# A change to a kernel

A Trainium2 kernel in raw Bass. Each change is traced through the code before it is run; then its result is given, and at the end why.

## The inputs

From the reference program:

~~~python
D_MODEL = 2048
BATCH = 1
SEQ = 128
DEPTH = 1
DEC_BATCH = 1
DEC_SEQ = 512
PAST_LEN = 128
GRID_W = 64
N_HEADS = 12
HEAD_DIM = 128
D_ATTN = N_HEADS * HEAD_DIM
D_SSM = 512
SSM_GROUP = 16
N_GROUPS = D_SSM // SSM_GROUP
STATE_DIM = 64
D_MIX = D_ATTN + D_SSM
D_IN = 3 * D_ATTN + D_SSM
WIN_H = 8
WIN_W = 16
Q_COL_BLOCK = 16
K_COL_BLOCK = 32
N_COL_BLOCKS = GRID_W // Q_COL_BLOCK
CTX_Q_BLOCK = 128
N_EXPERTS = 16
EXPERT_FF = 1024
CAPACITY_FACTOR = 2
EPS = 1e-6
NEG_INF = -1e30
kernel_name = "hymba_natten_s5_ec_diffusion_step"
~~~

The reference program's inputs, by name, type and shape:

~~~text
x_prompt: float32 [1, 128, 2048]
x_sample: float32 [1, 512, 2048]
cache_k: float32 [1, 1, 128, 12, 128]
cache_v: float32 [1, 1, 128, 12, 128]
state_ssm_re: float32 [1, 1, 2, 32, 64]
state_ssm_im: float32 [1, 1, 2, 32, 64]
c: float32 [1, 2048]
c_ctx: float32 [2048]
w_ada: float32 [1, 2048, 12288]
b_ada: float32 [1, 12288]
norm1_g: float32 [1, 2048]
norm2_g: float32 [1, 2048]
w_in: float32 [1, 2048, 5120]
q_norm_g: float32 [1, 128]
k_norm_g: float32 [1, 128]
rel_pos_bias: float32 [1, 12, 15, 31]
ssm_a_re: float32 [1, 2, 32, 64]
ssm_a_im: float32 [1, 2, 32, 64]
ssm_log_dt: float32 [1, 2, 32]
ssm_b_re: float32 [1, 2, 32, 64, 16]
ssm_b_im: float32 [1, 2, 32, 64, 16]
ssm_c_re: float32 [1, 2, 32, 16, 64]
ssm_c_im: float32 [1, 2, 32, 16, 64]
ssm_d: float32 [1, 512]
w_glu: float32 [1, 512, 512]
b_glu: float32 [1, 512]
w_out: float32 [1, 2048, 2048]
w_router: float32 [1, 2048, 16]
w_expert_gate: float32 [1, 16, 2048, 1024]
w_expert_up: float32 [1, 16, 2048, 1024]
w_expert_down: float32 [1, 16, 1024, 2048]
~~~

## The kernel

This version passes the check below. Parts that the changes do not touch are left out, as marked.

~~~python
from contextlib import ExitStack, contextmanager
import math
import numpy as np
import concourse.bass as bass
from concourse import mybir
F32 = mybir.dt.float32
U32 = mybir.dt.uint32
ALU = mybir.AluOpType
ACT = mybir.ActivationFunctionType
AX = mybir.AxisListType.X
P = 128
D = 2048
KT = D // P
N_CTX = 128
N_LAT = 512
# ... lines 16 to 18 left out
ROWS = N_LAT // GRID_W
HEADS = 12
# ... lines 21 to 26 left out
EXPERTS = 16
FF = 1024
CAP_L = 2 * N_LAT // EXPERTS
CAP_C = 2 * N_CTX // EXPERTS
SLOTS = CAP_L + CAP_C
# ... lines 32 to 37 left out
BANK = 512
ADA_RING = 4
ADA_PIECES = 16
KEY_START = [0, 64, 192, 256]
# ... lines 42 to 44 left out
START = 12
RING_SLOTS = 8
NEAR = 4
class Chain:
    def __init__(self, eng, sem):
        self.eng, self.sem, self.base, self.k = eng, sem, 0, 0
    def mark(self, ins):
        ins.then_inc(self.sem, 1)
        self.k += 1
    def wait(self):
        self.eng.wait_ge(self.sem, self.base + self.k)
    def link(self, ins):
        self.mark(ins)
        self.wait()
    @contextmanager
    def body(self, i, per):
        start, self.base, self.k = self.base + self.k, self.base + self.k + i * per, 0
        yield
        assert self.k == per, (self.k, per)
        self.base, self.k = start, 0
    def passed(self, n):
        self.base = self.base + n
def trunk_step(nc, t, out):
    ctx = ExitStack()
    with ctx:
# ... lines 70 to 74 left out
        def free_sem(name, start=START):
# ... lines 76 to 78 left out
        def apart(eng):
            eng.sem_inc(s_steps, 1)
        mod_d = nc.dram_tensor("mod_rows", (2, 6 * D), F32, kind="Internal").ap()
        u_d = nc.dram_tensor("u_rows", (TOK, D_SSM), F32, kind="Internal").ap()
        k_d = nc.dram_tensor("k_lags", (4, SSM_C, 8, 240), F32, kind="Internal").ap()
        h2_d = nc.dram_tensor("h2_rows", (TOK, D), F32, kind="Internal").ap()
        PS = ctx.enter_context(nc.psum_tensor("PS", [P, 8 * BANK], F32))
        def bank(b, n=BANK, at=0):
            return PS[:, b * BANK + at:b * BANK + at + n]
# ... lines 88 to 113 left out
        def take(n, parts=P):
            a = used[0]
            used[0] += n
            assert used[0] <= 31240, used[0]
            return work[0:parts, a:a + n]
# ... lines 119 to 121 left out
        Xs, Y, Ys = [take(1024).rearrange("p (g c) -> p g c", c=SSM_C) for _ in range(3)]
        D9, I9 = [take(576).rearrange("p (g j) -> p g j", j=9) for _ in range(2)]
        Df, If, c8, S8, mag8, H0, mh0 = [take(64) for _ in range(7)]
        sources_end = used[0]
        w_ada_ring = [take(4096).rearrange("p (k n) -> p k n", k=8) for _ in range(ADA_RING)]
        cT_wide = take(KT * 32).rearrange("p (k m) -> p k m", m=32)
        ada_rows = [take(BANK) for _ in range(2)]
        r_are, r_aim = [take(64, 64) for _ in range(2)]
# ... lines 130 to 135 left out
        x_rows = [mixT_[:, i * D:(i + 1) * D] for i in range(TT)]
        x_junk = work[:, 22 * P:22 * P + D]
# ... lines 138 to 143 left out
        A1, A2 = [take(2560) for _ in range(2)]
        BT = take(2048).rearrange("p (e n) -> p e n", e=16)
        W = take(16 * 144).rearrange("p (d i j c) -> p d i j c", d=2, i=8, j=9)
# ... lines 147 to 151 left out
        U, Ur = [take(640).rearrange("p (i n) -> p i n", i=8) for _ in range(2)]
# ... lines 153 to 156 left out
        u_stage = [take(BANK) for _ in range(2)]
        ring_at = used[0]
        NW = 5
        w_chunk = [take(1024) for _ in range(NW)]
# ... lines 161 to 163 left out
        fin_rows = [take(64, 64) for _ in range(2)]
# ... lines 165 to 172 left out
        late_ring = [take(4096).rearrange("p (k n) -> p k n", k=8) for _ in range(2)]
# ... lines 174 to 176 left out
        biasm = [take(768).rearrange("p (v n) -> p v n", v=3) for _ in range(2)]
        qT = [take(TOK) for _ in range(2)]
        kT = [take(TOK) for _ in range(2)]
        sq = [take(TOK) for _ in range(2)]
        kc_in = [take(128) for _ in range(2)]
        kcT = [take(128) for _ in range(2)]
        vc = [take(128) for _ in range(2)]
        knat = [take(128) for _ in range(2)]
        probs = [take(448) for _ in range(2)]
# ... lines 186 to 190 left out
        b_late = [take(512, 2) for _ in range(2)]
        row_late = [take(512, 2) for _ in range(2)]
        assert used[0] <= 12880
        at(0)
        w_out_ring = [take(8192).rearrange("p (k n) -> p k n", k=MIX_T) for _ in range(2)]
        x1 = hT_[:, :].rearrange("p (t d) -> p t d", t=TT)
        scale2 = take(2 * D).rearrange("p (c n) -> p c n", c=2)
        shift2 = take(2 * D).rearrange("p (c n) -> p c n", c=2)
        norm2 = take(D)
# ... lines 200 to 203 left out
        affT = take(TOK, 16)
        top_v = take(SLOTS, 16)
        top_i = take(SLOTS, 16).bitcast(U32)
        top_a = take(2 * SLOTS, 16).bitcast(U32)
        top_f = take(SLOTS, 16)
        at(7 * 4096)
        gate1.append(take(1024).rearrange("p (c n) -> p c n", c=2))
        gated = [take(512) for _ in range(2)]
        w_r = take(256).rearrange("p (k e) -> p k e", k=KT)
        aff = take(TT * 16).rearrange("p (t e) -> p t e", t=TT)
        stat = take(40).rearrange("p (t n) -> p t n", t=TT)
        h2 = [work[:, i * D:(i + 1) * D] for i in range(2)]
        def h2T(tt, b):
            first = 4 * b if b < 3 else HEADS + 1
            return mixT_[:, first * TOK:(first + 4) * TOK].rearrange("p (k t) -> p k t", k=4)[:, :, tt * P:(tt + 1) * P]
        junk = mixT_[:, HEADS * TOK:HEADS * TOK + BANK]
        ssq = take(TT * 4).rearrange("p (t n) -> p t n", t=TT)
        slot_gate = take(16, SLOTS)
        slot_row = take(16, SLOTS).bitcast(U32)
        row_from = [take(1, CAP_L).bitcast(U32) for _ in range(2)]
# ... lines 224 to 229 stand in the diff
        xs = [mixT_[:, D * (1 + i):D * (2 + i)] for i in range(2)]
        y_e = [mixT_[0:SLOTS, D * (3 + i):D * (4 + i)] for i in range(2)]
        xsT = [hT_[:, i * 1280:(i + 1) * 1280].rearrange("p (k s) -> p k s", k=KT) for i in range(2)]
        act_g = hT_[:, 2560:2560 + 8 * SLOTS]
        actT = [hT_[:, 3200 + i * 640:3840 + i * 640].rearrange("p (k s) -> p k s", k=8) for i in range(2)]
        s_xsum = sem("s_xsum")
        s_ssum = sem("s_ssum")
        s_nroot = sem("s_nroot")
        s_steps = sem("s_steps")
        s_const = sem("s_const")
        s_small = sem("s_small")
        s_bload = sem("s_bload")
        s_xa = sem("s_xa")
        s_xb = sem("s_xb")
        s_xn = sem("s_xn")
        s_xt = sem("s_xt")
        s_xev = sem("s_xev")
        s_xevd = sem("s_xevd")
        s_pt = sem("s_pt")
        s_pcol = sem("s_pcol")
# ... lines 250 to 349 left out
        s_slot = sem("s_slot")
# ... lines 351 to 353 left out
        s_row_to = sem("s_row_to")
        s_gath = [sem(f"s_gath{i}") for i in range(2)]
        s_xsT = sem("s_xsT")
        s_xsev = sem("s_xsev")
        s_used = free_sem("s_used")
        s_sg = sem("s_sg")
        s_hh = free_sem("s_hh")
        s_ye = free_sem("s_ye")
        s_scat = sem("s_scat")
        s_added = free_sem("s_added")
        s_xss = sem("s_xss")
        s_fin = sem("s_fin")
        s_dve = sem("s_dve")
        s_pool = sem("s_pool")
        y_out, new_k, new_v, st_re, st_im = (out[n] for n in ("y", "new_k", "new_v", "st_re", "st_im"))
        w_in_v = t["w_in"].rearrange("(k p) n -> p k n", p=P)
        w_ada_v = t["w_ada"].rearrange("(k p) n -> p k n", p=P)
        w_out_v = t["w_out"].rearrange("(k p) n -> p k n", p=P)
        w_gate_v = t["w_gate"].rearrange("e (b p i) n -> p e b i n", p=P, i=NEAR)
        w_up_v = t["w_up"].rearrange("e (b p i) n -> p e b i n", p=P, i=NEAR)
# ... lines 374 to 379 stand in the diff
            return 8 if isinstance(e, int) and e == 0 else 12 * e + 7
        def windows(a):
            if a == 4:
                return [(64, TT - 1, 0, P)]
            first = KEY_START[a]
            if first % P == 0:
                local = [(64, first // P, 0, P), (64 + P, first // P + 1, 0, P)]
            else:
                return [(0, first // P, 64, P), (P, first // P + 1, 0, P), (64 + 256, None, 0, P),
                        (2 * P, first // P + 2, 0, 64)]
            return local + [(64 + 256, None, 0, P)]
        block = ctx.enter_context(nc.Block())
        @block.sync
        def _(sp):
            for s, n in free:
                sp.sem_inc(s, n)
            sp.dma_start(consts[:, :], t["consts"]).then_inc(s_const, 16)
            for i, s_ in ((0, s_xa), (2, s_xb)):
                n = 2 if i == 0 else 3
                sp.dma_start(mixT_[:, i * D:(i + n) * D].rearrange("p (t d) -> p t d", t=n),
                             t["x"][i * P:(i + n) * P, :].rearrange("(t p) d -> p t d", p=P)).then_inc(s_, 16)
            def ada(n):
                col = BANK * (n // 4) + (D if n % 4 < 2 else 0)
                if n >= ADA_RING:
                    sp.wait_ge(s_ada_mm, n - ADA_RING + 1)
                sp.dma_start(w_ada_ring[n % ADA_RING], w_ada_v[:, 8 * (n % 2):8 * (n % 2) + 8, col:col + BANK])\
# ... lines 406 to 450 left out
            for h, name in enumerate(("b_re", "b_im", "b_re")):
                sp.dma_start(Brows[:, h], t[name]).then_inc(s_bload, 16)
            for h, name in enumerate(("c_re", "c_im", "c_re")):
# ... lines 454 to 456 left out
            def late(n):
# ... lines 458 to 460 left out
                cols = slice(2 * D + p * BANK, 2 * D + (p + 1) * BANK)
                sp.dma_start(late_ring[x], w_ada_v[:, 8 * x:8 * x + 8, cols]).then_inc(s_late[x], 16)
                if x == 0:
                    if p >= 2:
                        sp.wait_ge(s_late_row, p - 1)
                    sp.dma_start(b_late[p % 2], t["b_ada"][:, cols].to_broadcast([2, BANK])).then_inc(s_late[0], 16)
# ... lines 467 to 476 left out
            for qc in range(16):
                src = bass.AP(t["rpb"].tensor, qc, [[RPB_W, 8], [RPB_W * RPB_H, HEADS], [1, SPAN]])
# ... lines 479 to 504 left out
            sp.dma_start(w_out_ring[0], w_out_v[:, :, 0:BANK]).then_inc(s_wout[0], 16)
# ... lines 506 to 509 left out
            for n in range(4):
                s = n % 2
                if n >= 2:
                    sp.wait_ge(s_omm, START + 5 * (n - 1))
# ... lines 514 to 518 left out
                if n >= 1:
                    sp.dma_start(w_out_ring[s], w_out_v[:, :, n * BANK:(n + 1) * BANK]).then_inc(s_wout[s], 16)
                if n >= 2:
                    sp.wait_ge(s_x1, START + 5 * (n - 1))
                for c in range(2):
                    sp.dma_start(gate1[s][:, c, :], mod_d[1 - c:2 - c, 2 * D + n * BANK:2 * D + (n + 1) * BANK]
                                 .to_broadcast([P, BANK])).then_inc(s_g1[s], 16)
            for dst, part in ((scale2, 4), (shift2, 3)):
                for c in range(2):
                    sp.dma_start(dst[:, c, :], mod_d[1 - c:2 - c, part * D:(part + 1) * D].to_broadcast([P, D]))\
                        .then_inc(s_n2load, 16)
            sp.dma_start(norm2, t["norm2"].to_broadcast([P, D])).then_inc(s_n2load, 16)
            sp.dma_start(w_r.rearrange("p (b i) e -> p b i e", i=NEAR),
                         t["w_router"].rearrange("(b p i) e -> p b i e", p=P, i=NEAR)).then_inc(s_n2load, 16)
            def piece(e, j, r):
                dst = w_ring[r % RING]
                if j < 8:
                    n = 4 // NEAR
                    src = (w_gate_v, w_up_v)[j % 2][:, bass.ds(e, 1), n * (j // 2):n * (j // 2) + n]
                    src = src.rearrange("p e b i n -> p (e b) (i n)")
                    dst = dst.rearrange("p (b n) -> p b n", b=n)
                else:
                    src = w_down_v[:, bass.ds(e, 1), j - 8, :].rearrange("p e n -> p (e n)")
                sp.dma_start(dst, src).then_inc(s_w[r % RING], 16)
            sp.wait_ge(s_omm, START + 15)
            piece(0, 0, 0)
            sp.wait_ge(s_x1, START + 15)
            sp.wait_ge(s_n2rows, 2)
            piece(0, 1, 1)
            sp.wait_ge(s_omm, START + 20)
            piece(0, 2, 2)
            piece(0, 3, 3)
            sp.wait_ge(s_h2, NEAR * TT)
            piece(0, 4, 4)
            piece(0, 5, 5)
            sp.wait_ge(s_x1out, 16 * TT)
            piece(0, 6, 6)
            for s in range(2):
                sp.wait_ge(s_h2out[s], 16 * (3 - s))
            sp.wait_ge(s_h2T, 4 * TT)
            piece(0, 7, 7)
            def next_piece(e, j, r, before):
                sp.wait_ge(s_used, START + before + used_up_to(r - RING))
                apart(sp)
                piece(e, j, r)
            for q, j in enumerate(ORDER):
                next_piece(1 if j < 8 else 0, j, 8 + q, 0)
            with sp.Fori(0, EXPERTS // 2 - 1) as i:
                for s in range(2):
                    for q, j in enumerate(ORDER):
                        next_piece(2 * i + 2 + s - j // 8, j, 20 + 12 * s + q, 24 * i)
            last = 24 * (EXPERTS // 2 - 1)
            for j in range(8, 12):
# ... lines 572 to 578 stand in the diff
            for name, r, n in (("b_glu", 0, 4), ("ssm_d", 4, 4), ("norm1", 8, 16), ("q_norm", 24, 1), ("k_norm", 25, 1)):
                act.dma_start(prow[r:r + n, :], t[name]).then_inc(s_small, 16)
            act.dma_start(prow[26:58, :], t["b_ada"][0, 0:2 * D].rearrange("(r n) -> r n", n=P)).then_inc(s_small, 16)
            act.dma_start(ldt, t["log_dt"].rearrange("r (h o) -> (r h) o", o=1)).then_inc(s_rows, 16)
            for dst, name in ((r_are, "a_re"), (r_aim, "a_im"), (Q[:, 21, 0], "h0_re"), (Q[:, 21, 1], "h0_im")):
                act.dma_start(dst, t[name].rearrange("r (h s) -> (r h) s", h=2)).then_inc(s_rows, 16)
            act.wait_ge(s_pt, 1)
            act.wait_ge(s_pcol, 1)
            turned = bank(7, 32, 64)
            act.activation(cT[:, :], turned, ACT.Silu)
            act.wait_ge(s_pcol, 2)
            act.activation(cT_wide[:, :, 0:2], turned.rearrange("p (c k) -> p k c", c=2), ACT.Silu).then_inc(s_ct, 1)
            act.wait_ge(s_pcol, 3)
            for part, s_, tiles in ((0, s_xa, (0, 1)), (1, s_xb, (2, 3, 4))):
                act.wait_ge(s_, 16)
                for i in tiles:
                    if i:
                        act.wait_ge(s_xsum, i)
                    act.activation(x_junk, x_rows[i], ACT.Square, accum_out=small[:, 16 + i:17 + i]).then_inc(s_xsum, 1)
                act.wait_ge(s_xsum, tiles[-1] + 1)
                act.activation(small[:, 24 + tiles[0]:25 + tiles[-1]], small[:, 16 + tiles[0]:17 + tiles[-1]], ACT.Sqrt,
                               bias=eps[:, :], scale=1 / D).then_inc(s_xss, 1)
# ... lines 601 to 620 left out
            def powers_out(b, to):
                act.wait_ge(s_tabT, b + 1)
                for d, dst in ((0, slice(1, 9)), (1, slice(0, 8))):
                    to_ = to[:, 32 * d:32 * d + 32, dst]
# ... lines 625 to 634 left out
            for n, dst in enumerate((Df, If, c8, S8, mag8, H0)):
                act.activation(dst, bank(7, 64, 64 * n), ACT.Copy).then_inc(s_tab, 1)
# ... lines 637 to 654 left out
            def chunks_in(m):
# ... lines 656 to 659 left out
                rows = u_d[0:N_LAT, m * P:(m + 1) * P].rearrange("(j s r) n -> r j s n", s=8, r=ROWS)
                for r in range(ROWS):
                    act.dma_start(uc[8 * r:8 * r + 8], rows[r]).then_inc(s_uc, 16)
# ... lines 663 to 729 left out
            for g in range(6 * TT):
                m, at_ = (g - SSM_FIRST) // SSM_EACH, (g - SSM_FIRST) % SSM_EACH
                if g == 3:
                    for half, dst in enumerate((Y, Ys)):
                        act.wait_ge(s_rawT, half + 3)
                        act.activation(dst, bank(4 + 2 * half, 1024).rearrange("p (c g) -> p g c", c=SSM_C), ACT.Copy)\
# ... lines 736 to 804 left out
            def late_out(p):
                act.wait_ge(s_late_row, p + 1)
                cols = slice(2 * D + p * BANK, 2 * D + (p + 1) * BANK)
                act.dma_start(mod_d[:, cols], row_late[p % 2]).then_inc(s_late_out[p % 2], 16)
# ... lines 809 to 836 left out
            def square(n, tt):
                act.wait_ge(s_x1, START + 5 * n + tt + 1)
                act.wait_ge(s_ss2, START + 5 * n + tt)
                act.activation(junk, x1[:, tt, n * BANK:(n + 1) * BANK], ACT.Square, accum_out=ssq[:, tt, n:n + 1])\
# ... lines 841 to 844 left out
            for tt in range(TT):
                square(3, tt)
                act.wait_ge(s_ssum, tt + 1)
                act.activation(stat[:, tt, 5:6], stat[:, tt, 0:1], ACT.Sqrt, bias=eps[:, :], scale=1 / D).then_inc(s_nroot, 1)
                act.dma_start(y_out[tt * P:(tt + 1) * P, :], x1[:, tt, :]).then_inc(s_x1out, 16)
# ... lines 850 to 860 left out
            act.dma_start(gate2[0:CAP_L, :], mod_d[1:2, 5 * D:6 * D].to_broadcast([CAP_L, D])).then_inc(s_gate2, 16)
            act.dma_start(gate2[CAP_L:SLOTS, :], mod_d[0:1, 5 * D:6 * D].to_broadcast([CAP_C, D])).then_inc(s_gate2, 16)
            def tokens_out(e, s):
                for b in range(4):
                    act.wait_ge(s_xsT, 4 * e + b + 1)
                    rows = bank(7).rearrange("p (k r) -> p k r", k=4)
                    act.activation(xsT[s][:, 4 * b:4 * b + 4, 0:CAP_L], rows[:, :, 0:P:2], ACT.Copy)
                    act.activation(xsT[s][:, 4 * b:4 * b + 4, CAP_L:SLOTS], rows[:, :, 1:P:8], ACT.Copy).then_inc(s_xsev, 1)
            def hidden(e):
                act.wait_ge(s_used, START + done_gate_up(e))
                act.wait_ge(s_hh, START + 2 * e)
                act.activation(act_g[:, 0:6 * SLOTS], bank(0, 6 * SLOTS), ACT.Silu).then_inc(s_sg, 1)
                act.activation(act_g[:, 6 * SLOTS:8 * SLOTS], bank(1, 2 * SLOTS), ACT.Silu).then_inc(s_sg, 1)
# ... lines 874 to 877 left out
            with act.Fori(0, EXPERTS // 2 - 1) as i:
# ... lines 879 to 881 left out
            hidden(EXPERTS - 1)
        @block.tensor
        def _(pe):
            def turn(dst, src, parts=P):
                return pe.transpose(dst, src, ident[0:parts, 0:parts])
# ... lines 887 to 926 left out
            def powers_turned(b, first, n, mods):
# ... lines 928 to 930 left out
                for j in range(n):
                    last = turn(bank(7, 64, 64 * j), Q[:, first + j].rearrange("p h s -> p (h s)"), 64)
# ... lines 933 to 935 left out
            def u_block(k, tiles):
                if k % 2 == 0 and 0 in tiles:
                    landed_chunk(k // 2)
                for tt in tiles:
                    pe.wait_ge(s_hlat if tt < 4 else s_hctx, k + 1)
                    last = pe.matmul(bank(tt), hT[:, k, tt * P:(tt + 1) * P],
                                     w_chunk[k // 2 % NW][:, BANK * (k % 2):BANK * (k % 2) + BANK],
# ... lines 943 to 977 left out
            def turn_b(half):
                for c in range(SSM_C):
                    last = turn(bank(4 + 2 * half, 64, 64 * c), Brows[:, half:half + 2, :, c].rearrange("p h s -> p (h s)"), 64)
                last.then_inc(s_rawT, 1)
            def turn_c(half):
                for c in range(SSM_C):
                    last = turn(bank(4 + 2 * half, 64, 64 * c), Crows[:, c, half:half + 2, :].rearrange("p h s -> p (h s)"), 64)
# ... lines 985 to 1053 left out
            def y_(m):
                pe.wait_ge(s_T, 128 * (m + 1))
                pe.wait_ge(s_Hb, m + 1)
                for i in range(8):
                    dst = bank(3 + i // 4, P, P * (i % 4))[0:80, :]
                    pe.matmul(dst, U[:, i], T[:, i], start=True, stop=False)
                    pe.matmul(dst, Hb[:, i], W[:, 0, i, 1:9].rearrange("p j c -> p (j c)"), start=False, stop=False)
                    last = pe.matmul(dst, Hb[:, 8 + i], W[:, 1, i, 0:8].rearrange("p j c -> p (j c)"), start=False, stop=True)
# ... lines 1062 to 1109 left out
            def slot(g, k):
# ... lines 1111 to 1126 left out
                if 1 <= k < 6:
# ... lines 1128 to 1131 left out
                    for x, (col, _, _, _) in enumerate(windows(k - 1)):
                        last = turn(bank(7, P, x * P), probs[(gs + k - 1) % 2][:, col:col + P])
                    last.then_inc(s_pT, 1)
                if 2 <= k:
# ... lines 1136 to 1144 left out
                    for x, (_, tile, lo, hi) in enumerate(ws):
# ... lines 1146 to 1257 left out
            for k in range(1, 7):
                tt = (k + 2) // 3
                first = 5 * ((k + 2) % 3)
                out_tile(0, tt, others[first:first + 5])
# ... lines 1262 to 1285 left out
            for n in range(1, 4):
                pe.wait_ge(s_wout[n % 2], 16 * (n // 2 + 1))
                for tt in range(TT):
                    pe.wait_ge(s_x1, START + 5 * n + tt - 4)
# ... lines 1290 to 1294 left out
            for tt in range(4):
                pe.wait_ge(s_aff, tt + 1)
                last = turn(bank(0, P, P * tt)[0:EXPERTS, :], aff[:, tt, :])
# ... lines 1298 to 1300 left out
            turn(bank(1, P)[0:EXPERTS, :], aff[:, 4, :]).then_inc(s_affT, 1)
            pe.wait_ge(s_top, 1)
            turn(bank(2, 16)[0:SLOTS, :], top_v, 16)
            turn(bank(2, 16, 16)[0:SLOTS, :], top_f, 16).then_inc(s_topT, 1)
# ... lines 1305 to 1309 left out
            def hidden_at(u, f):
                return bank(2 * u, SLOTS, f * SLOTS) if f < 6 else bank(1, SLOTS, (2 * u + f - 6) * SLOTS)
            def landed(r, rounds):
                pe.wait_ge(s_w[r % RING], 16 * (rounds + r // RING + 1))
            def gate_up(s, j, r, rounds):
# ... lines 1315 to 1324 left out
                last.then_inc(s_used, 1)
            def down(e, s, k, r, rounds):
# ... lines 1327 to 1329 left out
                for c in range(3):
                    if k == 0:
                        pe.wait_ge(s_ye, START + 6 * (e - 1) + 2 * c + 2)
                    for g, first, n, col in ((0, 0, 32, c), (1, 32, 32, c), (2, 64, 16, c), (3, 32 * c, 32 if c < 2 else 16, 3)):
                        last = pe.matmul(bank(3 + c)[32 * g:32 * g + n, :], actT[s][:, k, first:first + n],
                                         w[:, k % 2, col * BANK:(col + 1) * BANK], start=(k == 0), stop=(k == 7))
                if k % 2 == 1:
                    last.then_inc(s_used, 1)
            def expert(e, s, r0, rounds, tokens):
                pe.wait_ge(s_xsev, 4 * e + 4)
                pe.wait_ge(s_hh, START + 2 * e)
                for j in range(9):
                    if j < 8:
                        gate_up(s, j, r0 + ORDER.index(j), rounds)
                    if j:
                        down(e - 1, 1 - s, j - 1, r0 + ORDER.index(8 + (j - 1) // 2), rounds)
                    if tokens is not None and j % 2 == 1:
                        if j == 1:
                            pe.wait_ge(s_gath[1 - s], tokens)
                        turn_four(e + 1, 1 - s, j // 2)
            pe.wait_ge(s_gath[0], 32)
            for b in range(4):
                turn_four(0, 0, b)
            pe.wait_ge(s_xsev, 4)
            for j in range(8):
                gate_up(0, j, j, 0)
                if j % 2 == 1:
                    if j == 1:
                        pe.wait_ge(s_gath[1], 32)
                    turn_four(1, 1, j // 2)
# ... lines 1360 to 1368 stand in the diff
            for k in range(6):
# ... lines 1370 to 1377 stand in the diff
                last_down(6, c)
                last_down(7, c).then_inc(s_used, 1)
        @block.vector
        def _(dve):
            ch = Chain(dve, s_dve)
            TT_, TS_, STT = dve.tensor_tensor, dve.tensor_scalar, dve.scalar_tensor_tensor
            dve.wait_ge(s_pt, 1)
            dve.tensor_copy(pcol[:, :], bank(7, 58)).then_inc(s_pcol, 1)
            dve.memset(cT_wide, 0.0).then_inc(s_pcol, 1)
            dve.wait_ge(s_pcol, 1)
            ch.link(TS_(q_gain[:, :], q_gain_raw, HD ** -0.5, None, ALU.mult))
            dve.memset(eps[:, :], EPS).then_inc(s_pcol, 1)
            ch.link(TS_(b_scale_c, b_scale_c, 1.0, None, ALU.add))
            dve.wait_ge(s_const, 16)
            ch.link(dve.tensor_reduce(eye16, ident.rearrange("p (i c) -> p c i", c=SSM_C), AX, ALU.add))
            for m in range(4):
                ch.mark(TS_(diagD[:, m], eye16, ssm_d_c[:, m:m + 1], None, ALU.mult))
            dve.tensor_reduce(sel[:, :], ident.rearrange("p (q r) -> p r q", q=4)[:, 0:2, :], AX, ALU.add).then_inc(s_pcol, 1)
            def discretised():
                dve.wait_ge(s_rows, 80)
                dve.wait_ge(s_ract, 1)
                r = r_tmp
                dt = r[0][:, 0:1]
                ch.mark(TS_(r[3], r_aim, dt, None, ALU.mult))
                TS_(r[1], r_are, dt, None, ALU.mult).then_inc(s_rdve, 1)
                ch.wait()
# ... lines 1404 to 1407 left out
                ch.link(TS_(r[5], r[3], 1 / (2 * math.pi), MAGIC, ALU.mult, ALU.add))
                ch.link(TS_(r[5], r[5], MAGIC, None, ALU.subtract))
                ch.link(STT(r[4], r[5], -C1, r[3], ALU.mult, ALU.add))
                ch.link(STT(r[4], r[5], -C2, r[4], ALU.mult, ALU.add))
                ch.link(STT(r[4], r[5], -C3, r[4], ALU.mult, ALU.add))
                ch.link(TS_(r[4], r[4], 3.1415925, -3.1415925, ALU.min, ALU.max))
                ch.link(STT(r[5], r[4], -1.0, r[4], ALU.mult, ALU.max))
                TS_(r[5], r[5], -1.0, math.pi / 2, ALU.mult, ALU.add).then_inc(s_rdve, 1)
# ... lines 1416 to 1421 left out
                ch.mark(TS_(r[8], Q[:, 0, 0], 1.0, None, ALU.subtract))
                ch.link(TT_(r[12], r[12], r[13], ALU.add))
# ... lines 1424 to 1428 left out
                ch.mark(TT_(r[10], r[10], r[13], ALU.add))
# ... lines 1430 to 1434 left out
                TS_(Q[:, 17, 0], r[9], -1.0, None, ALU.mult).then_inc(s_rdve, 1)
            def x_norm(i):
                dve.wait_ge(s_xss, 1 if i < 2 else 2)
                ch.link(dve.reciprocal(small[:, 32 + i:33 + i], small[:, 24 + i:25 + i]))
                TS_(x_rows[i], x_rows[i], small[:, 32 + i:33 + i], None, ALU.mult).then_inc(s_xn, 1)
# ... lines 1440 to 1452 left out
            for g in range(4):
                if g == 1:
                    discretised()
                for part in range(2):
# ... lines 1457 to 1462 left out
                    cols = bank(7, 8).rearrange("p (k c) -> p c k", c=2)
                    bias = (b_scale_c, b_shift_c)[part][:, 4 * g:4 * g + 4].unsqueeze(1).to_broadcast([P, 2, 4])
                    dst = (scale1, shift1)[part][:, :].rearrange("p (c k) -> p c k", c=2)[:, :, 4 * g:4 * g + 4]
                    if part == 0:
                        ch.link(TT_(dst, cols, bias, ALU.add))
                        TT_(dst, dst, norm1_c[:, 4 * g:4 * g + 4].unsqueeze(1).to_broadcast([P, 2, 4]), ALU.mult)\
                            .then_inc(s_mods, 1)
                    else:
                        TT_(dst, cols, bias, ALU.add).then_inc(s_mods, 1)
# ... lines 1472 to 1474 left out
                for k in range(4 * g, 4 * g + 4):
                    TS_(hT[:, k, 0:N_LAT], hT[:, k, 0:N_LAT], scale1[:, 16 + k:17 + k], shift1[:, 16 + k:17 + k], ALU.mult,
                        ALU.add).then_inc(s_hlat, 1)
            def groups(x, m):
                return x.rearrange("p (d m i) -> p d m i", d=2, m=4)[:, :, m, :]
            def input_rows():
# ... lines 1481 to 1490 left out
                ch.wait()
                dve.wait_ge(s_bbar, 2)
                ch.mark(TT_(x_flat, x_flat, scr[0], ALU.add))
                ch.mark(TT_(Xs, Xs, scr[1], ALU.subtract))
                ch.link(TT_(mh0, mag8, H0, ALU.mult))
            def input_matrices(m):
# ... lines 1497 to 1500 left out
                for d in range(2):
                    g = slice(32 * d + 8 * m, 32 * d + 8 * m + 8)
                    dst, tmp = [A[:, 1024 * d:1024 * d + 1024].rearrange("p (i s c) -> p i s c", i=8, s=8) for A in (A2, A1)]
                    for to, tab, src in ((dst, D9, X), (tmp, I9, Xs)):
                        power = tab[:, g, d:d + 8][:, :, ::-1].unsqueeze(3).to_broadcast([P, 8, 8, SSM_C])
                        ch.mark(TT_(to, src[:, g, :].unsqueeze(2).to_broadcast([P, 8, 8, SSM_C]), power, ALU.mult))
                ch.wait()
                TT_(A2[:, 0:2048], A2[:, 0:2048], A1[:, 0:2048], ALU.add).then_inc(s_Bp, 1)
# ... lines 1509 to 1512 left out
            def states(m):
# ... lines 1514 to 1523 left out
                for dst, tab, b in ((z1, cos, 2), (z2, S, 5)):
                    ch.mark(TT_(two_banks(dst), bank(b, 1024).rearrange("p (b n) -> p b n", b=2)[:, :, 0:480], two_banks(tab),
                                ALU.mult))
                    last = TT_(dst[:, 960:1280], bank(b + 2, 320), tab[:, 960:1280], ALU.mult)
# ... lines 1528 to 1530 left out
                ch.wait()
                dve.wait_ge(s_z, m + 1)
                ch.link(TT_(z1, z1, z2, ALU.add))
                first = z1.rearrange("p (d i n) -> p d i n", d=2, i=8)[:, :, :, 0]
                ch.link(TT_(first, first, groups(mh0, m), ALU.add))
                ch.link(dve.tensor_tensor_scan(G, magT.rearrange("p e n -> p (e n)"), z1, 0.0, ALU.mult, ALU.add))
# ... lines 1537 to 1551 left out
                dve.sem_inc(s_Hb, 1)
# ... lines 1553 to 1569 left out
            def slot(g, k):
# ... lines 1571 to 1573 left out
                if k < 5:
# ... lines 1575 to 1577 left out
                    if k < 4:
                        dve.wait_ge(s_biasm, g + 1)
                        ch.link(TT_(bank(6, 256), bank(6, 256), biasm[gs][:, VARIANT[k], :], ALU.add))
# ... lines 1581 to 1585 left out
                if k < 5:
                    dve.wait_ge(s_ex, 5 * g + k + 1)
                    ch.link(dve.reciprocal(small[:, 6 + b:7 + b], small[:, 4 + b:5 + b]))
                    TS_(probs[b][:, 64:64 + w], probs[b][:, 64:64 + w], small[:, 6 + b:7 + b], None, ALU.mult)\
                        .then_inc(s_pn, 1)
            def normed(h, which):
                dst, gain, done = ((qT, q_gain[:, :], s_qn), (kT, k_gain, s_kn))[which]
                dve.wait_ge(s_root, 2 * h + which + 1)
                ch.link(dve.reciprocal(rstd, rstd))
                STT(dst[h % 2], bank(2 * which, TOK), gain, rstd, ALU.mult, ALU.mult).then_inc(done, 1)
            def late_row(p):
# ... lines 1597 to 1600 left out
                ch.link(TT_(row, bank(4)[0:2, :], b_late[p % 2], ALU.add))
                ch.link(TT_(row, bank(4)[32:34, :], row, ALU.add))
                ch.link(TT_(row, bank(4)[64:66, :], row, ALU.add))
                TT_(row, bank(4)[96:98, :], row, ALU.add).then_inc(s_late_row, 1)
# ... lines 1605 to 1622 left out
            def gain(n, tt):
                dve.wait_ge(s_omm, START + 5 * n + tt + 1)
                dve.wait_ge(s_x1, START + 5 * n + tt - 1)
                buf = gated[(5 * n + tt) % 2]
                ch.link(TT_(buf, bank(tt), gate1[n % 2][:, 0 if tt < 4 else 1, :], ALU.mult))
                xs_ = x1[:, tt, n * BANK:(n + 1) * BANK]
                TT_(xs_, xs_, buf, ALU.add).then_inc(s_x1, 1)
            def norm(tt):
                c = 0 if tt < 4 else 1
                dve.wait_ge(s_ss2, START + 15 + tt + 1)
                dve.tensor_reduce(stat[:, tt, 0:1], ssq[:, tt, :], AX, ALU.add).then_inc(s_ssum, 1)
# ... lines 1634 to 1638 left out
                rows = h2[tt % 2].rearrange("t (b i p) -> t i b p", p=P, i=NEAR)
                natural = [x.rearrange("t (b p i) -> t i b p", p=P, i=NEAR) for x in (x1[:, tt, :], scale2[:, c, :], shift2[:, c, :])]
                for i in range(NEAR):
                    ch.mark(STT(rows[:, i], natural[0][:, i], stat[:, tt, 1:2], natural[1][:, i], ALU.mult, ALU.mult))
                ch.wait()
                for i in range(NEAR):
                    TT_(rows[:, i], rows[:, i], natural[2][:, i], ALU.add).then_inc(s_h2, 1)
            def route(tt):
# ... lines 1647 to 1650 left out
                TS_(aff[:, tt, :], aff[:, tt, :], stat[:, tt, 4:5], None, ALU.mult).then_inc(s_aff, 1)
# ... lines 1652 to 1666 left out
            dve.wait_ge(s_affT, 1)
            ch.link(dve.tensor_copy(affT[:, 0:N_LAT].rearrange("p (r c) -> p r c", r=ROWS),
                                    bank(0)[0:EXPERTS, :].rearrange("p (c r) -> p r c", r=ROWS)))
            for k in range(CAP_L // 8):
                if k == 6:
                    route(TT - 1)
                best(affT[:, 0:N_LAT], slice(8 * k, 8 * k + 8))
            dve.wait_ge(s_affT, 2)
            ch.link(dve.tensor_copy(affT[:, N_LAT:TOK], bank(1, P)[0:EXPERTS, :]))
            for k in range(CAP_C // 8):
                best(affT[:, N_LAT:TOK], slice(CAP_L + 8 * k, CAP_L + 8 * k + 8))
            lo, hi = top_a[:, 0:CAP_L], top_a[:, SLOTS:SLOTS + CAP_L]
            ch.mark(TS_(lo, top_i[:, 0:CAP_L], GRID_W - 1, 3, ALU.bitwise_and, ALU.logical_shift_left))
            ch.mark(TS_(hi, top_i[:, 0:CAP_L], 6, None, ALU.logical_shift_right))
            ch.link(dve.tensor_copy(top_f[:, CAP_L:SLOTS], top_i[:, CAP_L:SLOTS]))
            ch.mark(TS_(top_f[:, CAP_L:SLOTS], top_f[:, CAP_L:SLOTS], float(N_LAT), None, ALU.add))
            ch.link(TT_(lo, lo, hi, ALU.bitwise_or))
            dve.tensor_copy(top_f[:, 0:CAP_L], lo).then_inc(s_top, 1)
            dve.wait_ge(s_topT, 1)
            ch.mark(dve.tensor_copy(slot_gate, bank(2, 16)[0:SLOTS, :]))
# ... lines 1687 to 1692 stand in the diff
                dst = actT[s].rearrange("p k s -> p (k s)")
                dve.wait_ge(s_sg, 2 * e + 1)
                TT_(dst[:, 0:6 * SLOTS], bank(2, 6 * SLOTS), act_g[:, 0:6 * SLOTS], ALU.mult).then_inc(s_hh, 1)
# ... lines 1696 to 1709 stand in the diff
                    rows, cols = slice(32 * j, min(32 * j + 32, SLOTS)), slice(3 * BANK, 4 * BANK)
                    n = rows.stop - rows.start
                    STT(y_e[s][rows, cols], bank(3 + j)[96:96 + n, :], slot_gate[rows, bass.ds(e, 1)], gate2[rows, cols],
                        ALU.mult, ALU.mult).then_inc(s_ye, 1)
            hidden(0, 0)
            with dve.Fori(0, EXPERTS // 2 - 1) as i:
                for s in range(2):
                    hidden(2 * i + 1 + s, 1 - s)
# ... lines 1718 to 1724 stand in the diff
            TT_ = pool.tensor_tensor
            def complex_product(re, im, a, b, scratch):
                t0, t1 = scratch
                ch.mark(TT_(t0, a[0], b[0], ALU.mult))
                ch.link(TT_(t1, a[1], b[1], ALU.mult))
                ch.link(TT_(re, t0, t1, ALU.subtract))
                ch.mark(TT_(t0, a[0], b[1], ALU.mult))
                ch.link(TT_(t1, a[1], b[0], ALU.mult))
                ch.link(TT_(im, t0, t1, ALU.add))
            pool.wait_ge(s_rdve, 3)
            pool.wait_ge(s_ract, 5)
            c0, s0, t0, t1 = r_tmp[0], r_tmp[1], r_tmp[2], r_tmp[3]
            src = (r_tmp[7], r_tmp[6])
            for n, (re, im) in enumerate(((c0, s0), (r_tmp[4], r_tmp[5]), (Q[:, 18, 0], Q[:, 19, 0]))):
                complex_product(re, im, src, src, (t0, t1))
                src = (re, im)
            ch.mark(pool.tensor_copy(Q[:, 18, 1], Q[:, 18, 0]))
            ch.mark(pool.tensor_scalar(Q[:, 19, 1], Q[:, 19, 0], -1.0, None, ALU.mult))
            for k in (1, 2, 4):
                a = [Q[:, 8 * x:8 * x + k, x] for x in range(2)]
# ... lines 1745 to 1750 left out
            pool.sem_inc(s_qrows, 1)
# ... lines 1752 to 1754 left out
            pool.sem_inc(s_qrows, 1)
            def groups(x, m):
                return x.rearrange("p (d m i) -> p d m i", d=2, m=4)[:, :, m, :]
            def phases(m):
                if m:
                    pool.wait_ge(s_Hb, m)
                for x, tab in enumerate((c8, S8)):
                    dst = cs[:, x, :, 0].rearrange("p (d i) -> p d i", d=2)
                    ch.mark(pool.tensor_copy(dst, groups(tab, m)))
                ch.mark(pool.tensor_copy(magT.rearrange("p (d i) n -> p d i n", d=2),
                                         groups(mag8, m).unsqueeze(3).to_broadcast([P, 2, 8, 80])))
                ch.wait()
# ... lines 1767 to 1769 left out
                while k < 64:
# ... lines 1771 to 1778 left out
                    ch.link(TT_(cs[:, 1, :, k:2 * k], cs[:, 1, :, k:2 * k], tmp, ALU.add))
                    k *= 2
                ch.link(pool.tensor_copy(cs[:, :, :, 64:80], cs[:, :, :, 0:16]))
                pool.sem_inc(s_cs, 1)
            def output_matrices(m):
# ... lines 1784 to 1787 left out
                for d in range(2):
                    for h in range(2):
                        g = slice(32 * d + 8 * m + 4 * h, 32 * d + 8 * m + 4 * h + 4)
                        dst = W[:, d, 4 * h:4 * h + 4]
                        shape = [P, 4, 9, SSM_C]
                        ch.mark(TT_(dst, Y[:, g].unsqueeze(2).to_broadcast(shape), D9[:, g].unsqueeze(3).to_broadcast(shape),
# ... lines 1794 to 1796 left out
                        ch.link(TT_(dst, dst, W_tmp, ALU.subtract))
                pool.sem_inc(s_W, 1)
# ... lines 1799 to 1809 left out
            for h in range(HEADS):
                if h >= 2:
                    pool.wait_ge(s_mx, 5 * h - 5)
                for v in range(3):
                    base = spans[:, h, SPAN - 1 - BIAS_OFF[v]:SPAN - BIAS_OFF[v]]
                    view = bass.AP(base.tensor, base.offset, [list(base.ap[0]), [-1, 32], [-RPB_W, 8]])
                    last = TT_(biasm[h % 2][:, v, :].rearrange("p (k i) -> p k i", i=8), view,
                               masks[:, v, :].unsqueeze(2).to_broadcast([P, 32, 8]), ALU.add)
# ... lines 1818 to 1821 left out
            for c in range(2):
                ch.link(TT_(scale2[:, c, :], scale2[:, c, :], norm2, ALU.mult))
                TT_(scale2[:, c, :], scale2[:, c, :], norm2, ALU.add).then_inc(s_n2rows, 1)
            def rows_of(e, rows=slot_row):
                return rows[:, e:e + 1] if isinstance(e, int) else rows[:, bass.ds(e, 1)]
            def gather(e, s):
                if not isinstance(e, int) or e > 1:
                    pool.wait_ge(s_xsT, 4 * e - 4)
                    apart(pool)
                pool.tensor_copy(row_from[s], rows_of(e)[0:CAP_L]).then_inc(s_row, 1)
                pool.tensor_copy(ctx_from[s], rows_of(e, ctx_row)).then_inc(s_row, 1)
                pool.wait_ge(s_row, 2 * e + 2)
                apart(pool)
                for at_, rows in ((row_from[s], slice(0, P, 2)), (ctx_from[s], slice(1, P, 8))):
                    pool.indirect_dma_start(xs[s][rows], None, h2_d,
                                            bass.IndirectOffsetOnAxis(ap=at_, axis=0)).then_inc(s_gath[s], 16)
            def scatter(e, s):
                if not isinstance(e, int) or e > 0:
                    pool.wait_ge(s_scat, 16 * e)
                    apart(pool)
                pool.sem_inc(s_added, 1)
                pool.tensor_copy(row_to[s], rows_of(e)).then_inc(s_row_to, 1)
                pool.wait_ge(s_row_to, e + 1)
                apart(pool)
                pool.wait_ge(s_ye, START + 6 * e + 6)
# ... lines 1847 to 1852 stand in the diff
            pool.wait_ge(s_slot, 1)
            for s in range(2):
                pool.wait_ge(s_h2out[s], 16 * (3 - s))
            gather(0, 0)
            gather(1, 1)
            pool.wait_ge(s_x1out, 16 * TT)
            gather(2, 0)
            with pool.Fori(0, EXPERTS // 2 - 2) as i:
                for s in range(2):
# ... lines 1862 to 1870 stand in the diff
    from concourse import mybir as _mybir
    from concourse.bass_utils import run_bass_kernel_spmd as _run
    a = {k: _np.asarray(v) for k, v in inputs.items()}
    lat = a["x_sample"][0].reshape(ROWS, GRID_W, D).transpose(1, 0, 2).reshape(N_LAT, D)
    q, k = _np.arange(16)[:, None], _np.arange(32)[None, :]
    first = [_np.maximum(q - 8, 0), q, _np.minimum(q + 8, 16)]
    mask = _np.stack([_np.where((k >= f) & (k < f + 16), 0.0, NEG) for f in first], 1)
    mask = _np.repeat(mask.reshape(16, 96), 8, axis=0)
    consts = _np.concatenate([_np.eye(P), _np.ones((P, P)), mask], axis=1).astype(_np.float32)
    arrays = {
        "x": _np.concatenate([lat, a["x_prompt"][0]], axis=0),
        "c_rows": _np.stack([a["c_ctx"], a["c"][0]]).reshape(32, P),
        "cache_k": a["cache_k"].reshape(P, D_ATTN), "cache_v": a["cache_v"].reshape(P, D_ATTN),
        "h0_re": a["state_ssm_re"].reshape(32, P), "h0_im": a["state_ssm_im"].reshape(32, P),
        "w_ada": a["w_ada"][0], "b_ada": a["b_ada"], "norm1": a["norm1_g"].reshape(16, P), "norm2": a["norm2_g"],
        "w_in": a["w_in"][0], "q_norm": a["q_norm_g"], "k_norm": a["k_norm_g"],
        "rpb": _np.pad(a["rel_pos_bias"][0, :, ::-1, ::-1].reshape(-1), RPB_PAD),
        "a_re": a["ssm_a_re"].reshape(32, P), "a_im": a["ssm_a_im"].reshape(32, P),
        "log_dt": a["ssm_log_dt"].reshape(32, 2),
        "b_re": a["ssm_b_re"].reshape(64, STATE, SSM_C), "b_im": a["ssm_b_im"].reshape(64, STATE, SSM_C),
        "c_re": a["ssm_c_re"].reshape(64, SSM_C, STATE), "c_im": a["ssm_c_im"].reshape(64, SSM_C, STATE),
# ... lines 1892 to 1900 left out
    shapes = {"y": (TOK, D), "new_k": (P, D_ATTN), "new_v": (P, D_ATTN), "st_re": (32, P), "st_im": (32, P)}
# ... lines 1902 to 1905 left out
    y_lat = y[0:N_LAT].reshape(GRID_W, ROWS, D).transpose(1, 0, 2).reshape(1, N_LAT, D)
    return (y[N_LAT:TOK].reshape(1, N_CTX, D), y_lat,
            r["out_new_k"].reshape(1, 1, N_CTX, HEADS, HD), r["out_new_v"].reshape(1, 1, N_CTX, HEADS, HD),
            r["out_st_re"].reshape(1, 1, 2, 32, STATE), r["out_st_im"].reshape(1, 1, 2, 32, STATE))
~~~

## The check

Each version is built for the chip and then run in the instruction-level simulator with its race detector on. The run must end, and the outputs must be finite and agree with the reference within bounds. A version can fail by a data race, a semaphore race, a deadlock, NaN or inf, wrong values, a read of memory that it has not written, or a refusal by the build. The simulator fills memory that was never written with NaN and refuses most reads of bytes that still belong to an earlier tile. The race detector takes semaphore waits and drains, with what follows from them, as order. Queue order serves between TensorE's matmuls and transposes, except in the row-tile case below; on another engine it does not order a compute instruction's write after an earlier compute instruction's read, whatever the distance. It also counts as data races, when nothing orders them, two engines on one PSUM bank and 32-partition quadrant, reads included; two matmuls from different row tiles of one tiling mode into one bank and quadrant; and two Pool instructions in which different Q7 cores both read or both write the same 16 partitions, the cores being counted from each operand's start partition. A wait on an engine's compute instruction covers its earlier compute instructions. Most reads of SBUF or PSUM bytes last written under another tensor's name are refused, padding included.

## Change 1, to the kernel above

~~~diff
--- before.py
+++ after.py
@@ -224,6 +224,7 @@
         ctx_row = take(16, CAP_C).bitcast(U32)
         ctx_from = [take(1, CAP_C).bitcast(U32) for _ in range(2)]
         row_to = [take(1, SLOTS).bitcast(U32) for _ in range(2)]
+        half_row = [take(1, SLOTS).bitcast(U32) for _ in range(2)]
         RING = RING_SLOTS
         w_ring = [work[:, i * 4096:(i + 1) * 4096] for i in (1, 6, 2, 3, 4, 5)] + [hT_[:, 6144:6144 + 4096], work[:, 0:4096]]
         gate2 = mixT_[0:SLOTS, 0:D]
@@ -374,6 +375,8 @@
         w_down_v = t["w_down"].rearrange("e (b p i) n -> p e b (i n)", p=P, i=2)
         ORDER = [0, 1, 8, 2, 3, 9, 4, 5, 10, 6, 7, 11]
         USED = [0, 1, 3, 2, 4, 6, 5, 7, 9, 8, 10, 11]
+        def last_bank(c):
+            return bank((6, 7, 0)[c])
         def used_up_to(r):
             return r + 1 if r < 8 else r - (r - 8) % 12 + USED[(r - 8) % 12] + 1
         def done_gate_up(e):
@@ -572,7 +575,7 @@
                 next_piece(EXPERTS - 1, j, 12 + j, last)
             sp.wait_ge(s_vout, 16 * HEADS // 2)
             sp.wait_ge(s_finout, 32)
-            sp.wait_ge(s_scat, 16 * EXPERTS)
+            sp.wait_ge(s_scat, 16 * EXPERTS + 16)
         @block.scalar
         def _(act):
             act.dma_start(crow, t["c_rows"]).then_inc(s_small, 16)
@@ -1360,9 +1363,10 @@
             for e in range(1, EXPERTS):
                 expert(e, e % 2, 12 * e - 4, 0, 32 * ((e + 1) // 2 + 1) if e + 1 < EXPERTS else None)
             def last_down(k, c):
+                dst = last_bank(c)
                 w = w_ring[(12 * EXPERTS - 4 + k // 2) % RING].rearrange("p (k n) -> p k n", k=2)
                 for g, first, n, col in ((0, 0, 32, c), (1, 32, 32, c), (2, 64, 16, c), (3, 32 * c, 32 if c < 2 else 16, 3)):
-                    last = pe.matmul(bank(3 + c)[32 * g:32 * g + n, :], actT[1][:, k, first:first + n],
+                    last = pe.matmul(dst[32 * g:32 * g + n, :], actT[1][:, k, first:first + n],
                                      w[:, k % 2, col * BANK:(col + 1) * BANK], start=(k == 0), stop=(k == 7))
                 return last
             pe.wait_ge(s_hh, START + 2 * EXPERTS)
@@ -1370,8 +1374,6 @@
                 if k % 2 == 0:
                     landed(12 * EXPERTS - 4 + k // 2, 0)
                 for c in range(3):
-                    if k == 0:
-                        pe.wait_ge(s_ye, START + 6 * (EXPERTS - 2) + 2 * c + 2)
                     last_down(k, c)
             landed(12 * EXPERTS - 1, 0)
             for c in range(3):
@@ -1687,6 +1689,10 @@
             ch.link(dve.tensor_copy(ctx_row, bank(2, 16, 16)[CAP_L:SLOTS, :]))
             dve.tensor_copy(slot_row, bank(2, 16, 16)[0:SLOTS, :]).then_inc(s_slot, 1)
             ch.wait()
+            dve.wait_ge(s_slot, 1)
+            for half in range(2):
+                ch.mark(TS_(half_row[half], slot_row[:, EXPERTS - 1:EXPERTS], 1, half, ALU.logical_shift_left, ALU.bitwise_or))
+            ch.wait()
             dve.wait_ge(s_gate2, 32)
             def hidden(e, s):
                 dve.wait_ge(s_used, START + done_gate_up(e))
@@ -1696,14 +1702,21 @@
                 dve.wait_ge(s_sg, 2 * e + 2)
                 TT_(dst[:, 6 * SLOTS:8 * SLOTS], bank(1, 2 * SLOTS, 2 * SLOTS), act_g[:, 6 * SLOTS:8 * SLOTS], ALU.mult)\
                     .then_inc(s_hh, 1)
+            def last_result(e, s):
+                dve.wait_ge(s_added, START + e)
+                for j in range(3):
+                    dve.wait_ge(s_used, START + 12 * e + 9 + j)
+                    cols = slice(j * BANK, (j + 1) * BANK)
+                    STT(y_e[s][:, cols], last_bank(j)[0:SLOTS, :], slot_gate[:, e:e + 1], gate2[:, cols],
+                        ALU.mult, ALU.mult).then_inc(s_ye, 1)
+                    rows, cols = slice(32 * j, min(32 * j + 32, SLOTS)), slice(3 * BANK, 4 * BANK)
+                    n = rows.stop - rows.start
+                    STT(y_e[s][rows, cols], last_bank(j)[96:96 + n, :], slot_gate[rows, e:e + 1], gate2[rows, cols],
+                        ALU.mult, ALU.mult).then_inc(s_ye, 1)
             def result(e, s):
                 dve.wait_ge(s_added, START + e)
-                last = isinstance(e, int) and e == EXPERTS - 1
-                if not last:
-                    dve.wait_ge(s_used, START + 12 * e + 20)
+                dve.wait_ge(s_used, START + 12 * e + 20)
                 for j in range(3):
-                    if last:
-                        dve.wait_ge(s_used, START + 12 * e + 9 + j)
                     cols = slice(j * BANK, (j + 1) * BANK)
                     STT(y_e[s][:, cols], bank(3 + j)[0:SLOTS, :], slot_gate[:, bass.ds(e, 1)], gate2[:, cols],
                         ALU.mult, ALU.mult).then_inc(s_ye, 1)
@@ -1718,7 +1731,7 @@
                     result(2 * i + s, s)
             hidden(EXPERTS - 1, 1)
             result(EXPERTS - 2, 0)
-            result(EXPERTS - 1, 1)
+            last_result(EXPERTS - 1, 1)
         @block.gpsimd
         def _(pool):
             ch = Chain(pool, s_pool)
@@ -1847,6 +1860,17 @@
                 apart(pool)
                 pool.indirect_dma_start(y_out, bass.IndirectOffsetOnAxis(ap=row_to[s], axis=0), y_e[s], None,
                                         compute_op=ALU.add).then_inc(s_scat, 16)
+            def last_scatter(e, s):
+                pool.wait_ge(s_scat, 16 * e)
+                apart(pool)
+                pool.sem_inc(s_added, 1)
+                for half, done in enumerate((3, 6)):
+                    pool.wait_ge(s_ye, START + 6 * e + done)
+                    apart(pool)
+                    pool.indirect_dma_start(y_out.rearrange("t (h d) -> (t h) d", h=2),
+                                            bass.IndirectOffsetOnAxis(ap=half_row[half], axis=0),
+                                            y_e[s][:, half * D // 2:(half + 1) * D // 2], None,
+                                            compute_op=ALU.add).then_inc(s_scat, 16)
             pool.wait_ge(s_logit, TT)
             for s in range(2):
                 ch.link(pool.memset(xs[s], 0.0))
@@ -1862,9 +1886,10 @@
                     gather(2 * i + 3 + s, 1 - s)
                     scatter(2 * i + s, s)
             gather(EXPERTS - 1, 1)
-            for e in range(EXPERTS - 4, EXPERTS):
+            for e in range(EXPERTS - 4, EXPERTS - 1):
                 scatter(e, e % 2)
-            pool.wait_ge(s_scat, 16 * EXPERTS)
+            last_scatter(EXPERTS - 1, 1)
+            pool.wait_ge(s_scat, 16 * EXPERTS + 16)
 def kernel(**inputs):
     import numpy as _np
     import concourse.bacc as _bacc
~~~

### Trace

1. Hunks in order.
   - `half_row`: two new [80,1] U32 columns of `work`.
   - `last_bank(c)`: returns banks 6, 7, 0.
   - SP's final `s_scat` wait: 256 becomes 272.
   - `last_down` writes `last_bank(c)` instead of bank 3+c, and its `s_ye` wait at k == 0 is removed.
   - DVE: waits on `s_slot`, then two `TS_` fill `half_row`, closed by `ch.wait()`.
   - DVE: `last_result` is added, `result` loses its `last` branches, and the final call changes.
   - Pool: `last_scatter` makes two half-width accumulating scatters into a (1280, 1024) view of `y_out`.
   - Pool: the scatter loop is shortened to end at 14, and the last wait is 272.

2. Space, because the assert is near. From `at(7 * 4096)` = 28672: `gate1` 29696, `gated` 30720, `w_r` 30976, `aff` (80) 31056, `stat` 31096, `ssq` (20) 31116, `slot_gate` 31132, `slot_row` 31148, `row_from` 31150, `ctx_row` 31166, `ctx_from` 31168, `row_to` 31170, `half_row` 31172. In bytes that is 124688 against 31240 * 4 = 124960. The assert holds. Ring slot 6*4096 ends at 28672, so no `w_ring` entry covers the new columns. Any earlier occupants of columns 31170 and 31171 are on unprinted lines. The DVE write comes after `dve.wait_ge(s_topT, 1)`, deep in the final phase.

3. Values of `half_row`. `TS_(half_row[half], slot_row[:, 15:16], 1, half, logical_shift_left, bitwise_or)` gives 2*row + half. Both operations are bitwise on U32 in SBUF, the same family as the `lo` computation, so the lane is raw and exact. Could `slot_row` be read stale? Its copy carries `.then_inc(s_slot, 1)` and the added `dve.wait_ge(s_slot, 1)` waits for that completion. The Vector page of the Trainium skill warns that a same-engine read after write needs a semaphore, and here there is one. The two marks are followed by `ch.wait()`, so both columns have landed before `hidden(0, 0)`. Pool's DMA reads them after an `s_ye` wait that DVE meets much later, which orders the read.

4. View and bounds. `t (h d) -> (t h) d` with d = 1024 merges strides 2048 and 1024 into one row stride of 1024 with 1280 rows. Row 639 gives indices 1278 and 1279, in bounds. Half 0 pairs with `y_e[s][:, 0:1024]` and half 1 with `1024:2048`. Each index lands on the right half of its token row.

5. When may half 0 leave? `last_result` increments `s_ye` in this order: j=0 cols 0:512, j=0 strip rows 0:32 of cols 1536:2048, j=1 cols 512:1024, j=1 strip, j=2 cols 1024:1536, j=2 strip. At START+90+3 the columns 0:1024 are complete. Increments 4, 5 and 6 write only columns 1024 and above, disjoint from the running DMA's source. Half 1 waits for START+96, when all six are done.

6. Removed PE wait. It protected banks 3 to 5 from being overwritten while `result(14)` reads them. PE now writes 6, 7, 0, so that reuse is gone; but who held the new banks?
   - Bank 0: PE wrote gate columns of expert 15, and ACT reads them by `bank(0, 6 * SLOTS)`. DVE's `hidden(15)` waits for `s_sg` 31 and 32 before its products, and PE waits `s_hh` START+32 before any `last_down`. ACT's read is therefore finished.
   - Bank 7: the last `turn_four` is for expert 15, read by `tokens_out(15)`. `expert(15, ...)` began with `pe.wait_ge(s_xsev, 64)`, after the last ACT copy.
   - Bank 6: the printed expert code never touches it. Its printed DVE use is attention, long before PE's waits on DVE in the experts.
   The `s_hh` wait also covers the writes of `actT[1]`.

7. Concurrent engines. While PE fills 6, 7, 0, DVE may still run `result(14)` on banks 3, 4, 5: different banks. Afterwards DVE reads bank 6 at j=0 while PE may work on bank 7. `s_used` stands at START + 128 + 60 = START+188 after expert 15's pass, and each `last_down(7, c)` adds one. The waits START + 180 + 9 + j are 189, 190, 191, one per finished bank. ACT issues nothing after `hidden(EXPERTS - 1)`.

8. Accumulation in the new banks. Four column tiles write partitions 0:32, 32:64, 64:80 and 96:128 (96:112 for c=2), over 512 columns, each with `start=(k == 0)`. The PSUM page of the Trainium skill says the clearing covers a bank and the quadrants written, so the groups do not disturb each other and stale bits vanish. All contract over 128 partitions, so no two row tiles differ. DVE reads `[0:80]` and `[96:96+n]` with n = 32, 32, 16, exactly what was written.

9. `y_e[1]` reuse. `last_result` waits `s_added` START+15, met by the increment in `scatter(14)`, which follows `s_scat` >= 224, so scatter 13 has finished reading. `last_scatter` itself waits 240 first. No cycle arises: DVE needs nothing from `last_scatter` and PE no longer waits for `result(14)` here.

10. Semaphore totals. Scatters 0 to 14 give 240, the two halves 32 more, total 272. Two DMAs are in flight on `s_scat` together, and the DMA page warns that intermediate counts mean little then. The only waits past 240 ask for the full 272, so neither half can stand in for the other. `s_row_to` stops at 15 and nobody printed waits for 16.

11. Are the two accumulating DMAs a race? Nothing orders half 1 after half 0. The DMA page says accumulates on the same bytes lose additions. Half 0 touches only even rows of the view, half 1 only odd rows, so the bytes differ. Earlier scatters are closed by `pool.wait_ge(s_scat, 16 * e)`, and the plain `y_out` store by `s_x1out`. Open point: both instructions name the same whole view, so a checker that took the entire view as the footprint, not the indexed rows, would see unordered writes. The printed lines do not decide that; the actual accesses are disjoint.

12. Weighing. No fault is established. The riskiest new access is the unordered pair of half scatters, closed by the parity in `half_row`; next is PE's use of bank 0, closed by `pe.wait_ge(s_hh, START + 2 * EXPERTS)`. The forecast is a pass, with a data race on `y_out` as the leading alternative.

Verdict before the run: it passes the check (chance of passing: 73 in 100).

### Result

The version passed the check. It also gave the right result on a Trainium2 chip.

## Why change 1 passed

A near version was refused by the build:

~~~text
AssertionError: indirect_dma_start: the indexed AP [[2048, 640], [1, 1024]] (in_ when in_offset is given, out when out_offset is given) must be contiguous. The chip reads each indexed row at base + index * (product of the sizes after the offset axis) and ignores the AP's strides. Index a contiguous view instead, for example flatten the tensor and multiply the indices by the real row stride.
  line 1915, in kernel: trunk_step(nc, t, out)
  line 1730, in trunk_step: @block.gpsimd
  line 1878, in _: scatter(e, e % 2)
  line 1860, in scatter: pool.indirect_dma_start(y_out[:, cols], bass.IndirectOffsetOnAxis(ap=row_to[s], axis=0), y_e[s][:, cols],
~~~

From that version to this one (the hunks that bear on the fault; one other is left out):

~~~diff
--- before.py
+++ after.py
@@ -225,4 +225,5 @@
         ctx_from = [take(1, CAP_C).bitcast(U32) for _ in range(2)]
         row_to = [take(1, SLOTS).bitcast(U32) for _ in range(2)]
+        half_row = [take(1, SLOTS).bitcast(U32) for _ in range(2)]
         RING = RING_SLOTS
         w_ring = [work[:, i * 4096:(i + 1) * 4096] for i in (1, 6, 2, 3, 4, 5)] + [hT_[:, 6144:6144 + 4096], work[:, 0:4096]]
@@ -1689,4 +1690,8 @@
             dve.tensor_copy(slot_row, bank(2, 16, 16)[0:SLOTS, :]).then_inc(s_slot, 1)
             ch.wait()
+            dve.wait_ge(s_slot, 1)
+            for half in range(2):
+                ch.mark(TS_(half_row[half], slot_row[:, EXPERTS - 1:EXPERTS], 1, half, ALU.logical_shift_left, ALU.bitwise_or))
+            ch.wait()
             dve.wait_ge(s_gate2, 32)
             def hidden(e, s):
@@ -1852,12 +1857,19 @@
                 pool.wait_ge(s_row_to, e + 1)
                 apart(pool)
-                parts = ((6, slice(0, D)),)
-                if isinstance(e, int) and e == EXPERTS - 1:
-                    parts = ((3, slice(0, D // 2)), (6, slice(D // 2, D)))
-                for done, cols in parts:
+                pool.wait_ge(s_ye, START + 6 * e + 6)
+                apart(pool)
+                pool.indirect_dma_start(y_out, bass.IndirectOffsetOnAxis(ap=row_to[s], axis=0), y_e[s], None,
+                                        compute_op=ALU.add).then_inc(s_scat, 16)
+            def last_scatter(e, s):
+                pool.wait_ge(s_scat, 16 * e)
+                apart(pool)
+                pool.sem_inc(s_added, 1)
+                for half, done in enumerate((3, 6)):
                     pool.wait_ge(s_ye, START + 6 * e + done)
                     apart(pool)
-                    pool.indirect_dma_start(y_out[:, cols], bass.IndirectOffsetOnAxis(ap=row_to[s], axis=0), y_e[s][:, cols],
-                                            None, compute_op=ALU.add).then_inc(s_scat, 16)
+                    pool.indirect_dma_start(y_out.rearrange("t (h d) -> (t h) d", h=2),
+                                            bass.IndirectOffsetOnAxis(ap=half_row[half], axis=0),
+                                            y_e[s][:, half * D // 2:(half + 1) * D // 2], None,
+                                            compute_op=ALU.add).then_inc(s_scat, 16)
             pool.wait_ge(s_logit, TT)
             for s in range(2):
~~~

The easiest place to break was the indexed operand of the split scatter. Expert 15's rows now leave in two halves of 1024 columns, and the near version expressed that as `y_out[:, cols]` with `row_to[s]`. The build refused the view `[[2048, 640], [1, 1024]]`: by its message the chip reads each indexed row at base + index * (product of the sizes after the offset axis) and ignores strides, so row r would have been addressed at 1024 * r instead of 2048 * r. That rule comes from the message.

This version indexes the contiguous `y_out.rearrange("t (h d) -> (t h) d", h=2)`, whose row size is 1024, and supplies 2 * row + half from `TS_(half_row[half], ..., 1, half, ALU.logical_shift_left, ALU.bitwise_or)`. Address 1024 * (2r + half) is 2048r plus the half's offset, so the halves hit disjoint bytes.

The added `dve.wait_ge(s_slot, 1)` puts the completed `slot_row` copy before its read on the same engine. The bank move holds through `pe.wait_ge(s_hh, START + 2 * EXPERTS)` for bank 0 and `pe.wait_ge(s_xsev, 4 * e + 4)` for bank 7.

The trace in hindsight. The forecast was right. Step 4 decided it: the merged view has contiguous rows of 1024 and in-range indices 1278 and 1279 for row 639, though it checked bounds and never named the contiguity rule. Step 3 closed the index values and the `s_slot` order.

One sentence of step 6 is false: it gives attention as the printed DVE use of bank 6, but `states` also reads it through `bank(5, 1024)`, which spans banks 5 and 6; that use too lies long before the experts, so the conclusion stands. Recounted: 31172 columns are 124688 bytes; `s_used` waits are START+189 to 191; `s_ye` waits are START+93 and 96; `s_scat` ends at 272.

The result settles step 11's doubt: two unordered accumulating scatters on interleaved rows of one view were not reported as a race, and the chip's result was right. Step 2 left any earlier occupants of the new columns to unprinted lines, and steps 6 and 10 speak only for printed uses of bank 6 and printed waits on `s_row_to`.

To carry over. When an indirect DMA is narrowed to part of each row, check that the indexed view is contiguous and that index times its row size reaches the intended bytes; a column slice fails this, a flattened view with rescaled indices does not.
